# A change to a kernel

A Trainium2 kernel in raw Bass. Each change is traced through the code before it is run; then its result is given, and at the end why.

## The inputs

From the reference program:

~~~python
D_MODEL = 1024
BATCH = 1
SEQ = 1024
DEPTH = 2
CHUNK = 64
HEAD_DIM = 64
A_Q_HEADS = 8
A_KV_HEADS = 2
A_WINDOW = 128
A_WINDOW_CHUNKS = A_WINDOW // CHUNK
B_HEADS = 8
SB_BLOCK = 128
C_HEADS = 16
C_LEFT_CHUNKS = 8
C_REL_CLIP = 256
C_REL_SIZE = (CHUNK - 1) + C_REL_CLIP + 1
T5_BUCKETS = 32
T5_MAX_DIST = 128
N_GROUPS = 4
EXPERTS_PER_GROUP = 8
N_EXPERTS = N_GROUPS * EXPERTS_PER_GROUP
D_EXPERT = 512
MOE_TOP_K = 2
MOE_BLOCK = 128
DEEPNORM_ALPHA = (2 * DEPTH) ** 0.25
DEEPNORM_BETA = (8 * DEPTH) ** -0.25
LN_EPS = 1e-5
NEG_INF = -1e30
N_EVEN = (DEPTH + 1) // 2
N_ODD = DEPTH // 2
A_Q_W = A_Q_HEADS * HEAD_DIM
A_KV_W = A_KV_HEADS * HEAD_DIM
B_W = B_HEADS * HEAD_DIM
AB_SPLIT_SIZES = (A_Q_W, A_KV_W, A_KV_W, B_W, B_W, B_W)
AB_IN = sum(AB_SPLIT_SIZES)
AB_OUT = A_Q_W + B_W
C_W = C_HEADS * HEAD_DIM
kernel_name = "hybrid_swa_stickbreak_chunkattn_hmoe"
_drawn_inputs = setup_inputs
def setup_inputs(seed: int = 0) -> dict:
    key = jax.random.key(seed)
    ks = jax.random.split(key, 18)
    f32 = jnp.float32
    nrm = lambda k, shape, sc: jax.random.normal(k, shape, f32) * sc
    return {
        "x": nrm(ks[0], (BATCH, SEQ, D_MODEL), 1.0),
        "ab_w_in": nrm(ks[1], (N_EVEN, D_MODEL, AB_IN), D_MODEL ** -0.5),
        "ab_w_out": nrm(ks[2], (N_EVEN, AB_OUT, D_MODEL), AB_OUT ** -0.5 * DEEPNORM_BETA),
        "ab_sinks": nrm(ks[3], (N_EVEN, A_Q_HEADS), 0.5),
        "t5_bias": nrm(ks[4], (T5_BUCKETS, A_Q_HEADS), 0.5),
        "c_w_in": nrm(ks[5], (N_ODD, D_MODEL, 3 * C_W), D_MODEL ** -0.5),
        "c_w_out": nrm(ks[6], (N_ODD, C_W, D_MODEL), C_W ** -0.5 * DEEPNORM_BETA),
        "c_rel_bias": nrm(ks[7], (N_ODD, C_HEADS, C_REL_SIZE), 0.5),
        "ln_gain": 1.0 + nrm(ks[8], (DEPTH, 2, D_MODEL), 0.02),
        "ln_bias": nrm(ks[9], (DEPTH, 2, D_MODEL), 0.02),
        "moe_w_group": nrm(ks[10], (DEPTH, D_MODEL, N_GROUPS), D_MODEL ** -0.5),
        "moe_b_group": nrm(ks[11], (DEPTH, N_GROUPS), 0.01),
        "moe_w_router": nrm(ks[12], (DEPTH, N_GROUPS, D_MODEL, EXPERTS_PER_GROUP), D_MODEL ** -0.5),
        "moe_b_router": nrm(ks[13], (DEPTH, N_GROUPS, EXPERTS_PER_GROUP), 0.01),
        "moe_w_gate": nrm(ks[14], (DEPTH, N_EXPERTS, D_MODEL, D_EXPERT), D_MODEL ** -0.5),
        "moe_w_up": nrm(ks[15], (DEPTH, N_EXPERTS, D_MODEL, D_EXPERT), D_MODEL ** -0.5),
        "moe_w_down": nrm(ks[16], (DEPTH, N_EXPERTS, D_EXPERT, D_MODEL), D_EXPERT ** -0.5 * DEEPNORM_BETA),
    }
def setup_inputs(seed=0):
    import zlib
    import numpy as np
    out = dict(_drawn_inputs(seed))
    spreads = {}
    factors = {'ab_sinks': 25.416,
     'c_rel_bias': 2.957,
     'moe_b_group': 17.033,
     'moe_b_router': 7.258,
     't5_bias': 2.956}
    for name, (base, spread) in spreads.items():
        noise = np.random.default_rng([zlib.crc32(name.encode()), seed]).standard_normal(out[name].shape)
        drawn = base * np.exp(spread * noise) if base else spread * noise
        out[name] = jnp.asarray(drawn.astype(out[name].dtype))
    for name, factor in factors.items():
        out[name] = (out[name] * factor).astype(out[name].dtype)
    return out
~~~

## The kernel

This version passes the check below. Parts that the changes do not touch are left out, as marked.

~~~python
import math
from contextlib import ExitStack
import numpy as np
import concourse.bass as bass
import concourse.mybir as mybir
F32 = mybir.dt.float32
F32R = mybir.dt.float32r
BF16 = mybir.dt.bfloat16
I32 = mybir.dt.int32
ALU = mybir.AluOpType
ACT = mybir.ActivationFunctionType
AX = mybir.AxisListType
P = 128
SEQ = 1024
D = 1024
TILES = SEQ // P
CH = D // P
# ... lines 18 to 34 left out
AT_X_HI, AT_X_LO, AT_ROWS, AT_WORK = 0, 32, 64, 96
# ... lines 36 to 66 left out
class Layer:
    def __init__(self, pairs, first, fills):
        self.pairs = pairs
        self.steps = TILES * len(pairs)
        self.jobs = [Job(m, pairs[n]) for m, n in first]
        self.first = len(first)
        self.fills = []
        for f in fills:
            self.fills.append(list(range(len(self.jobs), len(self.jobs) + len(f))))
            self.jobs += [Job(m, pairs[n]) for m, n in f]
        self.index = {(j.m, j.pair.n): i for i, j in enumerate(self.jobs)}
        self.slot = [i if i < 3 else 0 for i in range(len(self.jobs))]
        first = range(self.first)
        halves = [(i, g) for g in range(2) for i in first]
        halves += [(i, g) for i in range(self.first, len(self.jobs)) for g in range(2)]
        self.nth = {half: n for n, half in enumerate(halves)}
        self.nth_split = {}
        for i, g in halves:
            if self.jobs[i].m != V:
# ... lines 86 to 88 left out
        for i, j in enumerate(self.jobs):
# ... lines 90 to 92 left out
        for pair, jobs in zip(pairs, self.fills):
            todo = [(i, g, part) for i in jobs for g in range(2) for part in range(2)]
# ... lines 95 to 100 left out
        for s in range(self.steps):
# ... lines 102 to 145 left out
def build(nc, x, ab_w_in, ab_w_out, ab_sinks, t5_bias, c_w_in, c_w_out, c_rel_bias, ln_gain, ln_bias,
          moe_w_group, moe_b_group, moe_w_router, moe_b_router, moe_w_gate, moe_w_up, moe_w_down, out):
    ctx = ExitStack()
    with ctx:
        def sb(name, shape, dt=F32):
            return ctx.enter_context(nc.sbuf_tensor(name, shape, dt))
        x1_dram = nc.dram_tensor("x1_rows", [SEQ, D], F32).ap()
        x2_dram = nc.dram_tensor("x2_rows", [SEQ, D], F32).ap()
        o_dram = nc.dram_tensor("expert_rows", [PAIRS, D], F32).ap()
# ... lines 155 to 169 left out
        plan = sb("plan", [P, EXTRA + 2], I32)
# ... lines 171 to 181 left out
        def place(kb, elements, dt=F32):
            names[0] += 1
            assert kb * 1024 + elements * (2 if dt == BF16 else 4) <= ARENA_KB * 1024
            return nc.alloc_sbuf_tensor_at(f"arena_{names[0]}", [P, elements], dt, offset=arena0 + int(kb * 1024))[:]
        class Pen:
            def __init__(self, kb):
                self.kb = kb
            def __call__(self, elements, dt=F32):
                a = place(self.kb, elements, dt)
                self.kb += (elements + 7) // 8 * 8 / KB
                return a
        x_hi = place(AT_X_HI, CH * SEQ, F32R).rearrange("p (c t) -> p c t", c=CH)
        x_lo = place(AT_X_LO, CH * SEQ, F32R).rearrange("p (c t) -> p c t", c=CH)
        rows_all = place(AT_ROWS, TILES * D).rearrange("p (t d) -> p t d", t=TILES)
        line_c = place(AT_WORK + 52, LINE_C)
        line_a = place(AT_WORK + 56, LINE_A)
        phase_sems = []
        def sems(*names):
            made = [nc.alloc_semaphore(n) for n in names]
            phase_sems.extend(made)
            return made
# ... lines 203 to 216 left out
        w_raw = [place(AT_WORK + 4 * m, CH * P) for m in range(3)]
# ... lines 218 to 222 left out
        def fetch_job(eng, layer, i):
            slot = LAYERS[layer].slot[i]
            for c0, w, at in LAYERS[layer].jobs[i].cols:
# ... lines 226 to 228 left out
        first_w_hi = [place(AT_WORK + 89 + 8 * i, CH * P, F32R) for i in range(2)]
        first_w_lo = [place(AT_WORK + 93 + 8 * i, CH * P, F32R) for i in range(2)]
        first_raw = [place(kb, CH * P) for kb in (AT_WORK + 93, AT_WORK + 101, 8)]
        def raw_of(layer, i):
            return first_raw[i] if layer == 1 and i < 3 else w_raw[LAYERS[layer].slot[i]]
        y_chunks = [place(AT_ROWS + 4 * n, SEQ) for n in range(CH)]
        def y_of(layer, n):
            return w_raw[0] if layer == 0 and n == CH - 1 else y_chunks[n]
        out_slots = [place(AT_WORK + 89 + 4 * i, D) for i in range(4)] + w_raw[1:3]
        out_slots += out_slots[0:2]
        out_in = lasting_sems(*[f"out_in{c}" for c in range(CH)])
        out_landed = [[(32 if c < 4 else 16) + 16 * layer for c in range(CH)] for layer in range(2)]
        def fetch_out(sp, layer, c):
            if layer == 0 and c < 4:
                for h in range(2):
                    r0 = c * DH + 256 * h
                    sp.dma_start(out_slots[c][DH * h:DH * (h + 1), :], w_out_of[0][r0:r0 + DH, :]
                                 ).then_inc(out_in[c], 16)
            else:
                sp.dma_start(out_slots[c], w_out_of[layer][c * P:(c + 1) * P, :]).then_inc(out_in[c], 16)
# ... lines 249 to 252 left out
        def split_hi(act, tile, src):
            return act.copy(tile, src)
        def split_lo(eng, tile, src, high):
            return eng.tensor_tensor(tile, src, high.bitcast(F32), ALU.subtract)
# ... lines 257 to 263 left out
        class Load:
            def __init__(self):
                pen = Pen(AT_WORK + 44)
# ... lines 267 to 269 left out
                consts_made, = sems("consts_made")
                tab_in, line_ready, ident_ready, turned, hi_kept, lo_kept, sink_in = sems(
# ... lines 272 to 307 left out
                def scalar(act, split_w, keep_half, first_split):
                    def keep_tile(t):
                        for g in (2 * t, 2 * t + 1):
                            act.wait_ge(turned, g + 1)
                            split_hi(act, cols_of(x_hi, g % 2, g // 2), by_chunk(g % 4)).then_inc(hi_kept, 1)
# ... lines 313 to 331 left out
                def vector(dve, split_w, keep_half):
                    def keep_tile(t):
                        for g in (2 * t, 2 * t + 1):
                            dve.wait_ge(hi_kept, g + 1)
                            split_lo(dve, cols_of(x_lo, g % 2, g // 2), by_chunk(g % 4),
                                     cols_of(x_hi, g % 2, g // 2)).then_inc(lo_kept, 1)
# ... lines 338 to 359 left out
                def tensor(pe, project):
                    def turn_tile(t):
                        pe.wait_ge(x_in[t], 16)
                        for g in (2 * t, 2 * t + 1):
                            if g >= 4:
                                pe.wait_ge(lo_kept, g - 3)
                            transpose_group(pe, bank(g % 4), rows_all[:, g // 2, :], 4 * (g % 2), 4, CH
                                            ).then_inc(turned, 1)
                    def first_halves(i):
                        for part in range(2):
                            project(i, 0, part)
                    pe.wait_ge(ident_ready, 2)
                    for t in range(5):
                        turn_tile(t)
                    first_halves(0)
                    turn_tile(5)
                    first_halves(1)
                    turn_tile(6)
                    first_halves(2)
                    turn_tile(7)
# ... lines 380 to 385 stand in the diff
            n_soft = sum(pair.soft for pair in plan.pairs)
            has_b = n_soft < len(plan.pairs)
            soft_steps = n_soft * TILES
            width, ahead = (256, 1) if n_a else (640, 0)
            WK = AT_WORK
            w_hi = first_w_hi + [place(WK + 32, CH * P, F32R)]
            w_lo = first_w_lo + [place(WK + 40, CH * P, F32R)]
            def w_slot(i):
                return i if i < plan.first else i % 2
            pen = Pen(WK + 12)
            q_hi, q_lo = [pen(SEQ, F32R) for _ in range(2)], [pen(SEQ, F32R) for _ in range(2)]
            k_hi, k_lo = [pen(SEQ, F32R) for _ in range(2)], [pen(SEQ, F32R) for _ in range(2)]
            v_r = [pen(SEQ) for _ in range(2)]
            assert pen.kb == WK + 52
            small = place(WK + 105, 64)
            v_t = place(WK + 4, SEQ)
            if has_b:
                keep = [pen(SEQ) for _ in range(2)]
                left = [[pen(SEQ) for _ in range(2)]]
                probs_t = [[pen(SEQ) for _ in range(2)] for _ in range(2)]
                left.append([pen(SEQ), place(AT_ROWS + 28, SEQ)])
                floor = place(WK + 8, SEQ)
                assert pen.kb <= WK + 89
                pen = Pen(WK + 60)
                biased = [pen(width + 8) for _ in range(2)]
                probs_a = [[pen(width + 8) for _ in range(2)] for _ in range(2)]
                assert pen.kb <= WK + 68
                pen = Pen(WK + 84.25)
                bias = [[pen(width) for _ in range(2)] for _ in range(2)]
                assert pen.kb <= WK + 89
            else:
                bias = [[pen(width) for _ in range(2)] for _ in range(2)]
                biased = [pen(width) for _ in range(2)]
                probs_a = [[pen(width) for _ in range(2)] for _ in range(2)]
                probs_t = [[pen(width) for _ in range(2)] for _ in range(2)]
                assert pen.kb <= WK + 89
            low = [[small[:, 2 * par + h:2 * par + h + 1] for h in range(2)] for par in range(2)]
            rowsum = [[small[:, 4 + 2 * par + h:5 + 2 * par + h] for h in range(2)] for par in range(2)]
            recip = [[small[:, 8 + 2 * par + h:9 + 2 * par + h] for h in range(2)] for par in range(2)]
            less_sinks = small[:, 16:24]
            last_values = [small[:, 24 + TILES * b:24 + TILES * (b + 1)] for b in range(2)]
# ... lines 427 to 437 stand in the diff
            t_ready, t_copied = (t_ready0, t_ready1), (t_copied0, t_copied1)
            bias_in = (bias_in0, bias_in1)
            B_TURN, B_PROJ, B_OUT = 4, 6, 7
            def need(eng, sem, n):
                if n > 0:
                    eng.wait_ge(sem, n)
            def probs_of(s, h):
                pair, t = plan.at(s)
                if pair.soft:
                    return probs_a[s % 2][h][:, ahead:]
                return left[s % 2][h][:, SEQ - pair.blocks[t] * P:]
            def b_of(pair):
                return pair.n % 2
            def score_pieces(pair, t, h):
                nk = pair.blocks[t] * P
                first = nk if nk <= BANK else nk // 2
                start = 2 * h * BANK + (0 if nk <= BANK else BANK - first)
                return start, [(a, first) for a in range(0, nk, first)]
            def score_cols(pair, t, h):
# ... lines 457 to 466 left out
            def _(sp):
# ... lines 468 to 486 left out
                sp.wait_ge(proj_done, 2 * len(plan.jobs))
# ... lines 488 to 490 left out
            def _(pe):
                def project(i, g, part):
                    steps = ((w_hi[w_slot(i)], x_hi), (w_hi[w_slot(i)], x_lo), (w_lo[w_slot(i)], x_hi))
                    for a in range(12 * part, 12 * part + 12):
# ... lines 495 to 503 left out
                        w, xs = steps[k]
                        mm = pe.matmul(job_bank(i, g), w[:, c * P:(c + 1) * P], xs[:, c, half_cols(g)],
                                       start=(a == 0), stop=(a == 23))
                    if part == 1:
                        mm.then_inc(proj_done, 1)
                def scores(s):
# ... lines 510 to 524 left out
                    for h in range(2):
                        done[h].then_inc(s_ready[h], 1)
# ... lines 527 to 544 left out
                def apply(s):
                    pair, t = plan.at(s)
                    if t % 4 == 0:
                        need(pe, y_kept, s // 4)
# ... lines 549 to 563 left out
                for s in range(plan.steps):
# ... lines 565 to 568 left out
                    if s + 1 < plan.steps:
# ... lines 570 to 580 left out
                    ahead_of_high = high(pair, t) and s + 1 < plan.steps and not plan.pieces[s][1]
# ... lines 582 to 588 left out
                apply(plan.steps - 1)
# ... lines 590 to 595 left out
            def free_for(eng, i):
                job = plan.jobs[i]
                n = job.pair.n
                if job.m == Q:
                    for h in range(2):
                        need(eng, s_ready[h], TILES * (n - 1))
                elif job.m == K and plan.before(n) is not None:
                    for h in range(2):
                        eng.wait_ge(s_ready[h], TILES * (plan.before(n) + 1))
            @block.scalar
            def _(act):
                def split_w(i):
                    act.wait_ge(raw_in[plan.slot[i]], raw_before[layer][plan.slot[i]] + plan.landed[i])
                    if i >= plan.first:
                        act.wait_ge(proj_done, plan.nth[i - 2, 1] + 1)
                    act.copy(w_hi[w_slot(i)], raw_of(layer, i)).then_inc(hi_ready, 1)
                def keep_half(i, g):
                    job = plan.jobs[i]
                    b, kv = job.pair.n % 2, job.pair.kv
                    cols = half_cols(g)
                    if job.m != V:
                        act.wait_ge(proj_done, plan.nth[i, g] + 1)
# ... lines 618 to 622 left out
                    if g == 1 and i != plan.first - 1 and plan.first <= i + 2 < len(plan.jobs):
# ... lines 624 to 639 left out
                def sigmoid(s, h):
                    pair, t = plan.at(s)
                    act.wait_ge(s_ready[h], s + 1)
# ... lines 643 to 654 left out
                lead.scalar(act, split_w, keep_half, lambda: act.wait_ge(lo_ready, 3 - lead.early))
                act.activation(small[:, 12:13], ident[:, 0:1], ACT.Exp)
                for i in range(plan.first):
                    keep_half(i, 1)
                begin(0)
                split_w(plan.first + 1)
                for s in range(plan.steps):
                    pair, t = plan.at(s)
                    if s + 1 < plan.steps:
                        begin(s + 1)
                    for i, g in plan.halves_ended(s, 0):
                        keep_half(i, g)
                    for h in range(2):
                        keep_turned(act, act.copy, s, h, "low")
                    if "values" in plan.group[s]:
                        for h in range(2):
                            keep_values(s, h)
                    if high(pair, t) and not pair.soft:
                        for h in range(2):
# ... lines 674 to 679 stand in the diff
                def split_w(i):
                    dve.wait_ge(hi_ready, i + 1 - lead.early)
                    split_lo(dve, w_lo[w_slot(i)], raw_of(layer, i), w_hi[w_slot(i)]).then_inc(lo_ready, 1)
                def keep_half(i, g):
                    job = plan.jobs[i]
                    b, kv = job.pair.n % 2, job.pair.kv
                    cols = half_cols(g)
                    if job.m == V:
                        dve.wait_ge(proj_done, plan.nth[i, g] + 1)
                    else:
                        dve.wait_ge(hi_kept, plan.nth_split[i, g] + 1)
                    if job.m == Q:
                        dve.scalar_tensor_tensor(out=q_lo[b][:, cols], in0=job_bank(i, g), scalar=DH ** -0.5,
                                                 in1=q_hi[b][:, cols].bitcast(F32), op0=ALU.mult, op1=ALU.subtract
                                                 ).then_inc(proj_kept, 1)
                    elif job.m == K:
                        split_lo(dve, k_lo[kv][:, cols], job_bank(i, g), k_hi[kv][:, cols]).then_inc(proj_kept, 1)
                    else:
                        old = [n for m, n in plan.index if m == V and n < job.pair.n]
# ... lines 699 to 705 left out
                    if g == 1 and i != plan.first - 1 and plan.first <= i + 2 < len(plan.jobs):
# ... lines 707 to 715 left out
                def lower(s, h):
                    pair, t = plan.at(s)
                    nk = pair.blocks[t] * P
                    dve.wait_ge(s_ready[h], s + 1)
# ... lines 720 to 755 left out
                def keep_y(s):
                    pair, t = plan.at(s)
                    dve.wait_ge(o_ready, s + 1)
                    y = y_of(layer, pair.n)
                    if pair.soft:
                        dve.tensor_copy(y[:, half_cols(t // 4)], bank(B_OUT)).then_inc(y_kept, 1)
                    else:
# ... lines 763 to 766 left out
                        ins.then_inc(y_kept, 1)
# ... lines 768 to 775 left out
                    dve.wait_ge(lead.sink_in, 16)
                    chain.link(dve.tensor_scalar(less_sinks, sinks[:], -1.0, None, ALU.mult))
                for i in range(plan.first):
                    keep_half(i, 1)
                begin(0)
                if plan.at(0)[0].soft:
                    scale(0)
                split_w(plan.first + 1)
                for s in range(plan.steps):
                    pair, t = plan.at(s)
                    if s + 1 < plan.steps:
                        begin(s + 1)
                    for i, g in plan.halves_ended(s, 0):
                        keep_half(i, g)
                    if s + 1 < plan.steps and plan.at(s + 1)[0].soft:
                        scale(s + 1)
                    if high(pair, t) and pair.soft:
                        for h in range(2):
                            keep_turned(dve, dve.tensor_copy, s, h, "high")
                    for i, g in plan.halves_ended(s, 1):
# ... lines 796 to 801 stand in the diff
                lead.gpsimd(pool)
                chain = Chain(pool, pool_seq)
                for n in range(n_soft):
                    pool.wait_ge(bias_in[n % 2], 32 * (n // 2 + 1))
                    first = CHUNK if n_a else 0
                    for h in range(2):
                        if first:
                            pool.memset(bias[n % 2][h][0:CHUNK, width - first:width], NEG)
                        pool.memset(bias[n % 2][h][0:CHUNK, 0:CHUNK], NEG)
                        ins = pool.memset(bias[n % 2][h][CHUNK:P, width - first - CHUNK:width], NEG)
                    ins.then_inc(bias_ready, 1)
                if has_b:
                    pool.wait_ge(lo_ready, 3)
                    pool.wait_ge(bias_ready, n_soft)
                    chain.link(pool.memset(floor, 0.0))
                    pool.affine_select(out=floor[:, SEQ - P:SEQ], in_=floor[:, SEQ - P:SEQ],
                                       compare_op=ALU.is_gt, fill=1.0, base=0,
                                       pattern=[[-1, P]], channel_multiplier=1).then_inc(consts_ready, 1)
        def norm_begin(dve, rows, t, chain, var_ready):
            st = stats[:, t % 4, :]
            dve.bn_stats(st[:, 0:6], rows[:, 0:BANK])
            chain.link(dve.bn_stats(st[:, 6:12], rows[:, BANK:D]))
            chain.link(dve.bn_aggr(st[:, 12:14], st[:, 0:12]))
            dve.tensor_scalar(st[:, 14:15], st[:, 13:14], LN_EPS, None, ALU.add).then_inc(var_ready, 1)
        def norm_root(act, t, var_ready, root_ready):
            st = stats[:, t % 4, :]
            act.wait_ge(var_ready, t + 1)
            act.activation(st[:, 15:16], st[:, 14:15], ACT.Sqrt).then_inc(root_ready, 1)
        def norm_scale(dve, t, chain, root_ready, scale_ready):
            st = stats[:, t % 4, :]
            dve.wait_ge(root_ready, t + 1)
            chain.link(dve.reciprocal(st[:, 16:17], st[:, 15:16]))
            dve.tensor_scalar(st[:, 17:18], st[:, 12:13], st[:, 16:17], -1.0, ALU.mult, ALU.mult
                              ).then_inc(scale_ready, 1)
        def norm_apply(act, rows, t, nth, scale_ready, normed):
            st = stats[:, t % 4, :]
            act.wait_ge(scale_ready, nth + 1)
            act.activation(rows, rows, ACT.Identity, bias=st[:, 17:18], scale=st[:, 16:17]).then_inc(normed, 1)
        def norm_gain(eng, rows, gain, t, normed, gained):
            eng.wait_ge(normed, t + 1)
            eng.tensor_tensor(rows, rows, gain, ALU.mult).then_inc(gained, 1)
# ... lines 843 to 854 stand in the diff
                (x_in, par_in, gain_in, yh_kept, yl_kept, wh_ready, wl_ready, mix_ready, added, var_ready, root_ready,
                 normed, x_turned, x_kept, x1_first, x1_out, log_ready, log_kept, chain_sem, chosen_sent, rank_ready, ones_sent,
                 list_done, lists_ready, sent, exp_done, counted, weighed,
                 route_scaled) = sems(
                     *[s + n for s in (
                         "x_in", "par_in", "gain_in", "yh_kept", "yl_kept", "wh_ready", "wl_ready", "mix_ready", "added",
                         "var_ready", "root_ready", "normed", "x_turned", "x_kept", "x1_first", "x1_out", "log_ready",
                         "log_kept", "chain", "chosen_sent", "rank_ready", "ones_sent", "list_done", "lists_ready",
                         "sent", "exp_done", "counted", "weighed", "route_scaled")])
                self.x1_first, self.x1_out = x1_first, x1_out
                self.lists_ready, self.weighed = lists_ready, weighed
                x_src = x[0] if layer == 0 else x2_dram
                N_PAR = 9
                T, G, E = TILES, GROUPS, EXPERTS
                most = 2 * max(len(group) for group in ROUTE_GROUPS)
                pen = Pen(AT_ROUTE)
                gmax, gkey, m1, m2, gap, gate, near = [pen(T) for _ in range(7)]
                gexp = pen(T * G).rearrange("p (t g) -> p t g", t=T)
                gcand, gneg = [pen(most // 2 * G).rearrange("p (t g) -> p t g", g=G) for _ in range(2)]
                sel, cand = [pen(most // 2 * E).rearrange("p (t e) -> p t e", e=E) for _ in range(2)]
# ... lines 875 to 887 left out
                one = place(AT_CHOICE, ENTRIES * E, BF16).rearrange("p (f e) -> p f e", f=ENTRIES)
                rank = place(AT_CHOICE + 1, ENTRIES)
                count_row = place(AT_CHOICE + 1.25, E)
# ... lines 891 to 894 left out
                ended = place(44, EXTRA * E).rearrange("p (j e) -> p j e", j=EXTRA)
# ... lines 896 to 902 left out
                    return bank(B_LIST if g == 0 else g - 1)
                def sync(sp):
                    for c in (4, 5):
                        fetch_out(sp, layer, c)
                    sp.dma_start(w_route[:, :, 0:G],
                                 moe_w_group[layer].rearrange("(p c) g -> p c g", c=CH)).then_inc(par_in, 16)
                    for g in range(G):
                        a = G + g * PER_GROUP
                        sp.dma_start(w_route[:, :, a:a + PER_GROUP],
                                     moe_w_router[layer, g].rearrange("(p c) e -> p c e", c=CH)).then_inc(par_in, 16)
                    sp.dma_start(b_route[:, 0:G],
                                 moe_b_group[layer:layer + 1, :].to_broadcast([P, G])).then_inc(par_in, 16)
                    sp.dma_start(b_route[:, G:],
                                 moe_b_router[layer:layer + 1].rearrange("o g e -> o (g e)").to_broadcast([P, E])
                                 ).then_inc(par_in, 16)
                    for cols, src in ((gain_cols, ln_gain), (bias_cols, ln_bias)):
                        sp.dma_start(cols, src[layer, 0:1, :].rearrange("o (p c) -> (o p) c", c=CH)
                                     ).then_inc(par_in, 16)
                    for c in (6, 7):
# ... lines 922 to 928 stand in the diff
                        sp.dma_start(gain_bias[:, k, :], src[layer, 0:1, :].to_broadcast([P, D])
                                     ).then_inc(gain_in, 16)
                    sp.wait_ge(wl_ready, CH)
                    moe.fetch(sp, 0, 0)
                    for t in range(T):
                        if t == T - 1:
                            sp.wait_ge(mix_ready, T)
                            moe.fetch(sp, 0, 1)
                        sp.wait_ge(normed, t + 1)
                        sp.dma_start(x1_dram[t * P:(t + 1) * P, :], rows_all[:, t, :]
                                     ).then_inc(x1_first if t < T // 2 else x1_out, 16)
                    moe.fetch(sp, 0, 2)
                def keep_at_work(pe, b, n):
                    for _ in range(n):
                        pe.matmul(bank(b)[:, 0:P], ident[:], ident[:], start=True, stop=True)
                def tensor(pe):
                    def sum_route():
                        pe.wait_ge(route_scaled, 1)
                        pe.matmul(bank(B_LOG)[:, 0:2 * (G + E)], ones, route_sums, start=True, stop=True
# ... lines 948 to 975 left out
                            f = ENTRY[g] + i
                            pe.wait_ge(ones_sent, f + 1)
                            mm = pe.matmul(bank(B_LIST)[:, 0:E], at_slot[:, i, :], at_block[:, i, :],
                                           start=(f == 0), stop=(f == ENTRIES - 1), skip_group_check=True)
                        mm.then_inc(list_done, 1)
                    def product(t, half, c, k, **more):
                        ys, w = ((x_hi, w_hi), (x_lo, w_hi), (x_hi, w_lo))[k]
                        return pe.matmul(bank(2 * (t % 2) + half), ys[:, c, t * P:(t + 1) * P],
                                         w[:, c, half * BANK:(half + 1) * BANK],
                                         start=(k == 0 and c == 0), stop=(k == 2 and c == CH - 1), **more)
                    def quarter(t, q):
                        half = q // 2
                        for a in range(12 * (q % 2), 12 * (q % 2) + 12):
                            mm = product(t, half, a % CH, a // CH)
                        return mm
                    def first_products(c, k, t):
                        for half in range(2):
                            mm = product(t, half, c, k, skip_group_check=True)
                        if k == 2 and c == CH - 1:
# ... lines 995 to 1010 stand in the diff
                            first_products(CH - 1, k, t)
                    for t in range(2, T):
                        pe.wait_ge(added, t - 1)
                        quarter(t, 0)
                        if t == 2:
                            sum_route()
                        router(0 if t == 2 else t - 1)
                        if t == T - 1:
                            ranks(1)
                        quarter(t, 1)
                        if t == 5:
                            ranks(0)
                        route_logits(0 if t == 2 else t - 1)
                        if t == 2:
                            router(1)
                        quarter(t, 2)
                        if t == 2:
                            route_logits(1)
                        if t == 6:
# ... lines 1030 to 1033 left out
                    ranks(2)
                    keep_at_work(pe, 0, 5)
                    router(T - 1)
                    keep_at_work(pe, 0, 3)
                    route_logits(T - 1)
                    lists(2)
                    keep_at_work(pe, 0, 11)
                    ranks(3)
                    pe.wait_ge(chosen_sent, len(ROUTE_GROUPS) + 1)
                    pe.matmul(bank(B_COUNT)[:, 0:E], ones_bf[:], so_far[:, T, :], start=True, stop=True
                              ).then_inc(counted, 1)
                    keep_at_work(pe, 0, 3)
                    lists(3)
                    keep_at_work(pe, 0, 10)
                    pe.wait_ge(lists_ready, FIRST)
                def list_extras(pe):
                    for f in range(ENTRIES):
                        pe.wait_ge(sent, MARKS)
                        mm = pe.matmul(bank(B_EXTRA)[:, 0:EXTRA], at_slot_x[:, f, :], at_block_x[:, f, :],
                                       start=(f == 0), stop=(f == ENTRIES - 1))
# ... lines 1054 to 1062 stand in the diff
                        for half in range(2):
                            act.wait_ge(x_turned, 2 * t + half + 1)
                            act.copy(x_t[:, half * BANK:(half + 1) * BANK], bank(B_TURN + half)).then_inc(x_kept, 1)
                    for t in range(T - 1):
                        norm_root(act, t, var_ready, root_ready)
                        keep_turned(t)
                    act.wait_ge(mix_ready, T)
                    split_gate(0)
                    keep_turned(T - 1)
                    norm_root(act, T - 1, var_ready, root_ready)
                    split_gate(1)
                def exponentials(act):
                    act.wait_ge(sent, EXPS)
                    act.activation(gexp, gexp, ACT.Exp)
                    act.activation(gap, gap, ACT.Exp).then_inc(exp_done, 1)
                dve_links = [0]
                def vector(dve):
# ... lines 1080 to 1088 stand in the diff
                        dve.wait_ge(mix_ready, t + 1)
                        if t == 0:
                            dve.wait_ge(x_in, 16 * T)
                        dve.scalar_tensor_tensor(out=rows, in0=rows, scalar=ALPHA, in1=bank(2 * (t % 2), 2),
                                                 op0=ALU.mult, op1=ALU.add).then_inc(added, 1)
                    def begin_norm(t):
                        dve.wait_ge(added, t + 1)
                        norm_begin(dve, rows_all[:, t, :], t, chain, var_ready)
                        if t == 0:
                            dve.wait_ge(gain_in, 32)
                    def norm_gained(t):
                        rows, st = rows_all[:, t, :], stats[:, t % 4, :]
                        dve.wait_ge(x_turned, 2 * (t + 1))
                        return dve.scalar_tensor_tensor(out=rows, in0=rows, scalar=st[:, 12:13],
                                                        in1=gain_bias[:, 0, :], op0=ALU.subtract, op1=ALU.mult)
                    def norm_factor(t):
                        st = stats[:, t % 4, :]
                        dve.wait_ge(root_ready, t + 1)
                        L(dve.reciprocal(st[:, 16:17], st[:, 15:16]))
                    def norm_ended(t):
# ... lines 1109 to 1331 left out
        ln_pars = place(176, 2 * D).rearrange("p (k n) -> p k n", k=2)
        ln_in = lasting_sems("ln_in")[0]
        class Moe:
            def __init__(self, layer):
# ... lines 1336 to 1343 left out
                self.sems = [nc.alloc_semaphore(s + self.n) for s in names]
                self.extra_sems = [nc.alloc_semaphore(s + self.n) for s in extra_names]
                self.raw = [place(AT_GATE, SLOT_W), place(0, SLOT_W), place(16, SLOT_W)]
                self.w_hi = [place(32 + 16 * w, SLOT_W, F32R) for w in range(3)]
                self.w_lo = [place(112 - 16 * w, SLOT_W, F32R) for w in range(3)]
                self.x_raw = [place(112 - 16 * w, SLOT_W) for w in range(3)]
# ... lines 1350 to 1352 left out
            def prime(self, pool):
                prime(pool, self.sems + self.extra_sems + [m for halves in self.raw_in for m in halves])
# ... lines 1355 to 1363 left out
            def run(self, before, combine):
                n = self.n
                (hi0, hi1, hi2, lo0, lo1, lo2, gate_done, up_done, down_done, xt_ready,
                 xh_kept, xl_kept, act_ready, h_ready, ht_ready, hh_kept, hl_kept, y_act, y_dve, rows_ready,
                 res_free) = self.sems
                (x_raw, x_hi_w, x_w, x_idx, x_row, x_turn, x_colh, x_cols, x_up, x_act, x_h, x_ht, x_hth, x_htl,
                 x_down, x_y) = self.extra_sems
                phase_sems.extend(self.sems + self.extra_sems + [m for halves in self.raw_in for m in halves])
                (rows_in0, rows_in1, y_out0, y_out1, x_rows_in, x_out, cleared, asked, w_sent, picked, tail_hi,
                 tail_lo) = sems(
# ... lines 1374 to 1381 left out
                w_hi, w_lo = self.w_hi, self.w_lo
                rows = [pen(D) for _ in range(2)]
                c_hi = [pen(D, F32R) for _ in range(2)]
                c_lo = [pen(D, F32R) for _ in range(2)]
                res = [pen(D) for _ in range(2)]
# ... lines 1387 to 1416 left out
                def mm_in(pe, w, b, o, wait_hi, wait_lo, wait_cols=None):
                    wait_hi()
                    parts = [(c_hi[b], w_hi[w]), (c_lo[b], w_hi[w]), (c_hi[b], w_lo[w])]
# ... lines 1420 to 1430 left out
                def mm_down(pe, wait_hi, wait_lo, half_done=None):
                    wait_hi()
                    for k, (hs, ws) in enumerate(((h_hi, w_hi[DOWN]), (h_lo, w_hi[DOWN]), (h_hi, w_lo[DOWN]))):
                        if k == 2:
                            wait_lo()
                        for s in range(2):
                            for c in range(FCH):
                                mm = pe.matmul(bank(B_Y + s), hs[:, c * P:(c + 1) * P],
                                               ws[:, c * D + s * BANK:c * D + (s + 1) * BANK],
# ... lines 1440 to 1450 left out
                def _(sp):
# ... lines 1452 to 1465 left out
                    for k, src in enumerate((ln_gain, ln_bias)):
                        sp.dma_start(ln_pars[:, k, :], src[self.layer, 1:2, :].to_broadcast([P, D])
# ... lines 1468 to 1668 left out
                def _(act):
                    def split_half(w, e, s):
                        act.wait_ge(self.raw_in[w][s], 1 + 16 * (e + 1))
                        cols = slice(s * HALF, (s + 1) * HALF)
                        act.copy(w_hi[w][:, cols], self.raw[w][:, cols]).then_inc(hi_ready[w], 1)
# ... lines 1674 to 1727 left out
                    def more(j):
                        for w in range(3):
# ... lines 1730 to 1732 left out
                            act.copy(w_hi[w], self.x_raw[w]).then_inc(x_hi_w, 1)
# ... lines 1734 to 1751 left out
                def _(dve):
                    def split_half(w, e, s):
                        cols = slice(s * HALF, (s + 1) * HALF)
                        dve.wait_ge(hi_ready[w], 1 + 2 * e + s + 1)
                        split_lo(dve, w_lo[w][:, cols], self.raw[w][:, cols], w_hi[w][:, cols]
# ... lines 1757 to 1760 left out
                    def keep_cols(e, b):
                        dve.wait_ge(xh_kept, 1 + e + 1)
                        split_lo(dve, c_lo[b], bank(B_XT, 2), c_hi[b]).then_inc(xl_kept, 1)
# ... lines 1764 to 1773 left out
                    def step(e, i, b, last):
# ... lines 1775 to 1786 left out
                        split_lo(dve, h_lo, bank(B_HT), h_hi).then_inc(hl_kept, 1)
# ... lines 1788 to 1840 left out
                    def more(j):
                        for w in range(3):
                            dve.wait_ge(x_hi_w, 1 + 3 * j + w + 1)
                            ins = split_lo(dve, w_lo[w], self.x_raw[w], w_hi[w])
                        ins.then_inc(x_w, 1)
                        dve.wait_ge(x_colh, 1 + j + 1)
                        split_lo(dve, c_lo[0], bank(B_XT, 2), c_hi[0]).then_inc(x_cols, 1)
# ... lines 1848 to 1850 left out
                        split_lo(dve, h_lo, bank(B_HT), h_hi).then_inc(x_htl, 1)
# ... lines 1852 to 1862 left out
        class Combine:
            def __init__(self, layer):
                self.layer, self.last = layer, layer == 1
                self.firsts = [place(kb, D) for kb in (128, 136, 140, 112, 120, 96, 104, 160)]
                self.seconds = [place(kb, D) for kb in (132, 144, 148, 116, 124, 100, 108, 164)]
                self.rows = [place(AT_ROWS + 4 * t, D) for t in range(TILES)]
# ... lines 1869 to 1872 left out
                self.diags = [[place(AT_GATE + t + k / 2, P) for t in range(TILES)] for k in range(2)]
                homes = (32, 36, 40, 12) + ((16, 20, 24, 28) if self.last else ())
                self.x1 = [place(kb, D) for kb in homes] + self.rows[self.ahead:]
                self.tail_hi, self.tail_lo = place(156, D, F32R), place(152, D, F32R)
                self.picks = place(AT_PICKS, SEQ, F32R)
# ... lines 1878 to 1904 left out
            def split_early_hi(self, act, i):
                if not self.last:
                    act.wait_ge(raw_in[i], raw_before[1][i] + LAYERS[1].landed[i])
                    split_hi(act, first_w_hi[i], first_raw[i]).then_inc(early_hi, 1)
            def split_early(self, dve, i):
                if not self.last:
                    dve.wait_ge(early_hi, i + 1)
                    split_lo(dve, first_w_lo[i], first_raw[i], first_w_hi[i])
# ... lines 1913 to 1975 left out
            def begin(self):
# ... lines 1977 to 1979 left out
                (summed, added, var_ready, root_ready, scale_ready, normed, gained, shifted, ended, turned,
                 hi_kept, lo_kept, out_done, chain_sem) = sems(*[s + n for s in (
# ... lines 1982 to 2050 left out
                def scalar(act, split_w=None, keep_half=None, first_split=None):
                    def keep_tile(t):
# ... lines 2053 to 2055 left out
                        for g in (2 * t, 2 * t + 1):
                            act.wait_ge(turned, g + 1)
                            split_hi(act, cols_of(x_hi, g % 2, g // 2), by_chunk(g % 2)).then_inc(hi_kept, 1)
# ... lines 2059 to 2077 left out
                def vector(dve, split_w=None, keep_half=None):
                    chain = Chain(dve, chain_sem)
                    def keep_tile(t):
                        for g in (2 * t, 2 * t + 1):
                            dve.wait_ge(hi_kept, g + 1)
                            split_lo(dve, cols_of(x_lo, g % 2, g // 2), by_chunk(g % 2),
                                     cols_of(x_hi, g % 2, g // 2)).then_inc(lo_kept, 1)
# ... lines 2085 to 2160 left out
        for layer in range(2):
# ... lines 2162 to 2168 left out
def kernel(**inputs):
# ... lines 2170 to 2177 left out
    out = nc.dram_tensor("out_rows", (1, SEQ, D), F32, kind="ExternalOutput").ap()
# ... lines 2179 to 2181 left out
~~~

## The check

Each version is built for the chip and then run in the instruction-level simulator with its race detector on. The run must end, and the outputs must be finite and agree with the reference within bounds. A version can fail by a data race, a semaphore race, a deadlock, NaN or inf, wrong values, a read of memory that it has not written, or a refusal by the build. The simulator fills memory that was never written with NaN and refuses most reads of bytes that still belong to an earlier tile.

## Change 1, to the kernel above

~~~diff
--- before.py
+++ after.py
@@ -380,6 +380,9 @@
                     pe.wait_ge(lo_kept, 2 * TILES)
                 self.half_ready = lambda pe: pe.wait_ge(lo_kept, TILES)
                 self.sync, self.gpsimd, self.scalar, self.vector, self.tensor = sync, gpsimd, scalar, vector, tensor
+        AT_W_HI, AT_W_LO = AT_WORK + 12, AT_WORK + 44
+        Y_EARLY = 2
+        out_hi = place(AT_W_HI, CH * D, F32R).rearrange("p (c n) -> p c n", c=CH)
         def attention(layer, lead):
             plan = LAYERS[layer]
             n_a = sum(pair.kind == "a" for pair in plan.pairs)
@@ -427,11 +430,11 @@
             (hi_ready, lo_ready, proj_done, hi_kept, proj_kept, o_ready, y_kept, bias_ready, dve_seq, pool_seq,
              consts_ready, s_ready0, s_ready1, s_read0, s_read1, low_ready0, low_ready1, e_ready0, e_ready1,
              p_ready0, p_ready1, t_ready0, t_ready1, t_copied0, t_copied1, bias_in0,
-             bias_in1) = sems(*[f"{s}_{layer}" for s in (
+             bias_in1, y_hi) = sems(*[f"{s}_{layer}" for s in (
                  "hi_ready", "lo_ready", "proj_done", "hi_kept", "proj_kept", "o_ready", "y_kept", "bias_ready",
                  "dve_seq", "pool_seq", "consts_ready", "s_ready0", "s_ready1", "s_read0", "s_read1", "low_ready0",
                  "low_ready1", "e_ready0", "e_ready1", "p_ready0", "p_ready1",
-                 "t_ready0", "t_ready1", "t_copied0", "t_copied1", "bias_in0", "bias_in1")])
+                 "t_ready0", "t_ready1", "t_copied0", "t_copied1", "bias_in0", "bias_in1", "y_hi")])
             s_ready, s_read = (s_ready0, s_ready1), (s_read0, s_read1)
             low_ready, e_ready = (low_ready0, low_ready1), (e_ready0, e_ready1)
             p_ready = (p_ready0, p_ready1)
@@ -674,6 +677,15 @@
                             keep_turned(act, act.copy, s, h, "high")
                     for i, g in plan.halves_ended(s, 1):
                         keep_half(i, g)
+                act.wait_ge(proj_done, 2 * len(plan.jobs))
+                for c in range(Y_EARLY):
+                    act.wait_ge(y_kept, 2 * (c + 1))
+                    split_hi(act, x_hi[:, c, :], y_of(layer, c)).then_inc(y_hi, 1)
+                    if c == 0:
+                        for h in range(2):
+                            act.wait_ge(s_ready[h], plan.steps - TILES)
+                        act.wait_ge(out_in[0], out_landed[layer][0])
+                        split_hi(act, out_hi[:, 0, :], out_slots[0])
             @block.vector
             def _(dve):
                 chain = Chain(dve, dve_seq)
@@ -796,6 +808,8 @@
                         keep_half(i, g)
                     if s > 0 and s % 4 == 0:
                         keep_y(s - 1)
+                dve.wait_ge(y_hi, 1)
+                split_lo(dve, x_lo[:, 0, :], y_of(layer, 0), x_hi[:, 0, :])
                 keep_y(plan.steps - 1)
             @block.gpsimd
             def _(pool):
@@ -843,12 +857,11 @@
         def norm_shift(pool, rows, shift, t, gained, shifted):
             pool.wait_ge(gained, t + 1)
             pool.tensor_tensor(rows, rows, shift, ALU.add).then_inc(shifted, 1)
-        AT_W_HI, AT_W_LO = AT_WORK + 12, AT_WORK + 44
         class MixerOut:
             def __init__(self, layer, moe):
                 self.layer, self.moe = layer, moe
                 n = f"_m{layer}"
-                w_hi = place(AT_W_HI, CH * D, F32R).rearrange("p (c n) -> p c n", c=CH)
+                w_hi = out_hi
                 w_lo = place(AT_W_LO, CH * D, F32R).rearrange("p (c n) -> p c n", c=CH)
                 x_t = place(AT_WORK, D)
                 gain_bias = place(AT_WORK + 4, 2 * D).rearrange("p (k n) -> p k n", k=2)
@@ -922,7 +935,8 @@
                         sp.wait_ge(wl_ready, c - 5)
                         fetch_out(sp, layer, c)
                     for t in range(T):
-                        sp.wait_ge(yl_kept, t + 1)
+                        if t > 0:
+                            sp.wait_ge(yl_kept, t)
                         sp.dma_start(rows_all[:, t, :], x_src[t * P:(t + 1) * P, :]).then_inc(x_in, 16)
                     sp.wait_ge(wl_ready, 6)
                     for k, src in enumerate((ln_gain, ln_bias)):
@@ -995,16 +1009,17 @@
                             mm.then_inc(mix_ready, 1)
                     for c in range(CH - 1):
                         for k in range(3):
-                            if k == 0:
-                                pe.wait_ge(yh_kept, c + 1)
-                                pe.wait_ge(wh_ready, c + 1)
-                            if k == 1:
-                                pe.wait_ge(yl_kept, c + 1)
+                            if k == 0 and c >= Y_EARLY:
+                                pe.wait_ge(yh_kept, c + 1 - Y_EARLY)
+                            if k == 0 and c > 0:
+                                pe.wait_ge(wh_ready, c)
+                            if k == 1 and c > 0:
+                                pe.wait_ge(yl_kept, c)
                             if k == 2:
                                 pe.wait_ge(wl_ready, c + 1)
                             for t in range(2):
                                 first_products(c, k, t)
-                    pe.wait_ge(yl_kept, CH)
+                    pe.wait_ge(yl_kept, CH - 1)
                     pe.wait_ge(wl_ready, CH)
                     for t in range(2):
                         for k in range(3):
@@ -1054,9 +1069,11 @@
                     mm.then_inc(counted, 1)
                 def scalar(act, split_gate):
                     for c in range(CH):
-                        split_hi(act, x_hi[:, c, :], y_of(layer, c)).then_inc(yh_kept, 1)
-                        act.wait_ge(out_in[c], out_landed[layer][c])
-                        split_hi(act, w_hi[:, c, :], out_slots[c]).then_inc(wh_ready, 1)
+                        if c >= Y_EARLY:
+                            split_hi(act, x_hi[:, c, :], y_of(layer, c)).then_inc(yh_kept, 1)
+                        if c > 0:
+                            act.wait_ge(out_in[c], out_landed[layer][c])
+                            split_hi(act, w_hi[:, c, :], out_slots[c]).then_inc(wh_ready, 1)
                     def keep_turned(t):
                         if t >= 1:
                             act.wait_ge(log_ready, t + 1)
@@ -1080,9 +1097,11 @@
                     chain = Chain(dve, chain_sem)
                     L = chain.link
                     for c in range(CH):
-                        dve.wait_ge(yh_kept, c + 1)
-                        split_lo(dve, x_lo[:, c, :], y_of(layer, c), x_hi[:, c, :]).then_inc(yl_kept, 1)
-                        dve.wait_ge(wh_ready, c + 1)
+                        if c >= Y_EARLY:
+                            dve.wait_ge(yh_kept, c + 1 - Y_EARLY)
+                        if c > 0:
+                            split_lo(dve, x_lo[:, c, :], y_of(layer, c), x_hi[:, c, :]).then_inc(yl_kept, 1)
+                            dve.wait_ge(wh_ready, c)
                         split_lo(dve, w_lo[:, c, :], out_slots[c], w_hi[:, c, :]).then_inc(wl_ready, 1)
                     def add(t):
                         rows = rows_all[:, t, :]
~~~

### Trace

1. Hunks in order.
 - `AT_W_HI`, `AT_W_LO` move up; `Y_EARLY = 2`; one shared `out_hi` at AT_WORK+12, 32 KiB.
 - Attention gains the semaphore `y_hi`.
 - ScalarE tail in attention: waits on `proj_done`, `y_kept`, `s_ready`, `out_in[0]`; writes `x_hi` chunks 0 and 1, and `out_hi` chunk 0.
 - VectorE tail: waits `y_hi`, writes `x_lo` chunk 0, before `keep_y(plan.steps - 1)`.
 - MixerOut: `w_hi = out_hi`; the row loads wait `yl_kept >= t`; PE waits renumbered; ScalarE and VectorE loops skip the chunks done early.

2. Address of `out_hi[:, 0, :]`: AT_WORK+12 to +16 KiB. In attention the pen starts at `WK + 12`, and `q_hi` is allocated first with 4 KiB per tile, so this is exactly `q_hi[0]`. Does PE still read it? `b_of` is `pair.n % 2`. Each layer has 8 pairs (4+4 for layer 0, 16 heads over 2 for layer 1), so 64 steps. `free_for` waits `TILES * (n - 1)` before Q of pair n, which makes n the position. Pair 6 holds buffer 0 during steps 48 to 55; pair 7 holds buffer 1. The tail waits `s_ready[h] >= plan.steps - TILES` = 56 for both h; `scores(s)` increments each once, so step 55 is finished. Matmuls complete in program order by the Trainium skill's TensorE page. `k_hi`, `k_lo` and `v_r` lie from +28 upwards. The question closes on the 56.

3. Writes of earlier contents to `q_hi[0]`: the last is ScalarE's own high half for pair 6, which the pair's scores consumed before `s_ready` reached 56. No later Q job uses buffer 0.

4. `x_hi[:, 0:2, :]` is 0 to 8 KiB, and `x_lo[:, 0, :]` is 32 to 36 KiB. The readers on PE are the projections. `project` increments `proj_done` on part 1 of each job half, so `2 * len(plan.jobs)` means every half ended. `first_raw[2]` is at 8 KiB, thus chunk 2, untouched. VectorE's write of `x_lo` comes after `y_hi >= 1`, which follows the same `proj_done` wait. Both overwrites are ordered.

5. Are y chunks 0 and 1 whole when read? `keep_y` runs at steps 3, 7, 11, 15, one increment each: `y_kept` is 2 after chunk 0 and 4 after chunk 1. The waits are `2 * (c + 1)` = 2 and 4. Pairs 0 and 1 are soft in both layers, so each half is the single `tensor_copy` that carries the increment. `y_of(layer, 0)` and `(layer, 1)` are AT_ROWS+0 and +4; the stick-breaking tile at AT_ROWS+28 is clear of them.

6. Does `out_slots[0]` hold the weights? It is at AT_WORK+89, the place of `first_w_hi[0]`. Sync waits for all of `proj_done`, then the left-out lines 488 to 490 follow; MixerOut's sync starts at chunks 4 and 5, so chunks 0 to 3 must be fetched in attention. `out_landed[0][0]` is 32 and layer 0 makes two DMAs of 16 for that chunk; layer 1 adds 16 and waits 48. Both are full totals, as the DMA page of the Trainium skill demands for landed data.

7. Can the tails lock? ScalarE increments `y_hi` before it waits on `s_ready` or the DMA. VectorE blocks on `y_hi >= 1` before its last `keep_y`. ScalarE needs from VectorE only `y_kept` 2 and 4, and its loop's items, which VectorE issued inside its own loop. Step 63's scores and `apply` need kept operands from loops already passed, not the last `keep_y`. Sync needs only `proj_done`. No cycle appears. `y_hi` goes 0, 1, 2 from a single engine and has one waiter at 1, met by one identifiable increment.

8. The high write of `out_hi` chunk 0 has no increment, nor has VectorE's `x_lo` chunk 0. MixerOut's PE now reads `x_hi`, `w_hi`, `x_lo` chunk 0 with no wait for them, and VectorE reads `w_hi` chunk 0 likewise. What orders these? The boundary code is left out. The old MixerOut, however, began with ScalarE's `split_hi(act, x_hi[:, c, :], y_of(layer, c))` with no wait on `y_kept`, although VectorE writes those chunks in attention; it also overwrote `x_hi` with no wait on PE. `split_early` writes `first_w_lo` with no increment, but PE waits on `lo_kept`, a later increment of VectorE, before it consumes it. So, from the old MixerOut, a phase boundary likely waits for completed work of PE, ScalarE and VectorE, unincremented writes included. The new reads lean on that same boundary.

9. VectorE counts in MixerOut. c=0: only `w_lo` chunk 0, `wl_ready` 1. c=1: `x_lo` chunk 1 (high from attention), `yl_kept` 1; waits `wh_ready >= 1`, which is ScalarE's chunk 1. c=2: waits `yh_kept >= 1`, ScalarE's first y chunk, which is 2. c=7: `yh_kept >= 6`, `wh_ready >= 7`; final `yl_kept` 7, `wl_ready` 8. ScalarE makes 6 `yh_kept` and 7 `wh_ready`. All match.

10. PE counts. c=0: only `wl_ready >= 1` at k=2. c=1: `wh_ready >= 1`, `yl_kept >= 1`. c=2: `yh_kept >= 1`. c=6: `yh_kept >= 5`, `wh_ready >= 6`, `yl_kept >= 6`. Chunk 7: `yl_kept >= 7`, `wl_ready >= 8`, and VectorE's own waits bring in both high parts. Each index names the right chunk.

11. Buffer reuse in sync. `fetch_out` of 6 overwrites `out_slots[0]` after `wl_ready >= 1`: VectorE has read it, and ScalarE's read ended before the boundary. Chunk 7 waits 2, and VectorE's chunk 1 followed `wh_ready` 1. Row loads: t=0 overwrites y chunk 0, whose two readers are both in attention; t=1 waits `yl_kept >= 1`, chunk 1; t=7 waits 7. For t=2 the high reader is covered through VectorE's `yh_kept` wait.

12. Legality and space: `out_hi` occupies bytes the old `w_hi` had, within the arena. `split_hi` is an ScalarE copy SBUF to SBUF in F32R, `split_lo` a VectorE subtract as before. One semaphore is added; the total cannot be formed from the printed lines. Values are computed from identical operands, so numbers should not move. Other waits on `yh_kept`, `yl_kept` or `wh_ready` in left-out lines would be untouched; none is printed.

13. Weighing: no fault found. The riskiest access is `split_hi(act, out_hi[:, 0, :], out_slots[0])` over `q_hi[0]` while pair 7 still runs; `act.wait_ge(s_ready[h], plan.steps - TILES)` closes it. The remaining doubt lies in the unseen boundary and semaphore total. The forecast is that the version passes.

Verdict before the run: it passes the check (chance of passing: 88 in 100).

### Result

The version passed the check.

## Why change 1 passed

A near version read memory that it had not written, or went out of bounds:

~~~text
RuntimeError: Attempt to read data for sbuf tensor arena_126_5425 (id: 146) accessed memory that's potentially conflicting with
  - arena_28_76 (line 185, 
~~~

From that version to this one:

~~~diff
--- before.py
+++ after.py
@@ -862,5 +862,5 @@
                 self.layer, self.moe = layer, moe
                 n = f"_m{layer}"
-                w_hi = place(AT_W_HI, CH * D, F32R).rearrange("p (c n) -> p c n", c=CH)
+                w_hi = out_hi
                 w_lo = place(AT_W_LO, CH * D, F32R).rearrange("p (c n) -> p c n", c=CH)
                 x_t = place(AT_WORK, D)
~~~

The fragile place is ownership of chunk 0 of the mixer's high weights. Attention's tail writes it with `split_hi(act, out_hi[:, 0, :], out_slots[0])`. MixerOut no longer writes it, because `if c > 0:` guards its `split_hi(act, w_hi[:, c, :], out_slots[c])`. VectorE's `split_lo(dve, w_lo[:, c, :], out_slots[c], w_hi[:, c, :])` and PE's first products still read it. `w_hi = out_hi` makes those reads use the tensor that was written.

The near version differs only there: it placed a fresh tensor at the same `AT_W_HI`. The bytes and address were the same, but chunk 0 belonged to another tensor. Its message says a read of `arena_126_5425` conflicts with `arena_28_76`. Counting the printed `place` calls gives 5 up to `line_a`, 3 for `w_raw`, 4 and 3 for the first weights, 8 `y_chunks` and 4 slots. `out_hi` is then the 28th, if the left-out lines place none. The pair is therefore likely `w_hi` against `out_hi`; the message is cut and names neither.

The rule comes from the check's statement and the message: most reads of bytes that still belong to an earlier tile are refused. Time order is a separate matter: `act.wait_ge(s_ready[h], plan.steps - TILES)` waits for 56, so pair 6 has finished with `q_hi[0]`.

On a chip. No chip run of this version is shown, and a pass in the simulator leaves that open.

The trace in hindsight. The forecast was right, but the decisive fact was missed. Step 1 notes `w_hi = out_hi`, and step 12 treats it only as "bytes the old `w_hi` had"; neither asks under which tensor chunk 0 is written and read. Steps 2 to 4 and 9 to 11 close the timing, and their counts recompute: 56, 7 `yl_kept`, 6 `yh_kept`, 7 `wh_ready`, 8 `wl_ready`. Step 8 infers the phase boundary, whose code is left out. Step 5 (soft pairs and step order), step 6 (the fetches) and step 7 (sync's needs) also rest partly on unprinted lines. The pass settles the semaphore total for the build and the boundary for the simulator only.

To carry over. When a change moves the write of part of an arena buffer into an earlier phase, check that the later reader uses the same tensor handle, since an equal offset and shape do not carry ownership in this checker.
